# A change to a kernel

A Trainium2 kernel in raw Bass for eight cores. Each change is traced through the code before it is run; then its result is given, and at the end why.

## The inputs

From the reference program:

~~~python
D_MODEL = 1024
BATCH = 2
SEQ = 8192
DEPTH = 1
MLA_HEADS = 8
MLA_Q_LORA = 256
MLA_KV_LORA = 128
MLA_NOPE_DIM = 64
MLA_ROPE_DIM = 32
MLA_V_DIM = 64
FOX_HEADS = 8
FOX_HEAD_DIM = 64
D_FF = 4 * D_MODEL
Q_BLOCK = 128
ROPE_THETA = 10000.0
NORM_EPS = 1e-6
MAX_POS_OFFSET = 1024
FORGET_BIAS_LO = 1.0
FORGET_BIAS_HI = 6.0
IN_SPLITS = (MLA_Q_LORA, MLA_KV_LORA, MLA_ROPE_DIM,
             FOX_HEADS * FOX_HEAD_DIM, FOX_HEADS * FOX_HEAD_DIM, FOX_HEADS * FOX_HEAD_DIM,
             FOX_HEADS, D_MODEL, D_MODEL)
D_IN = sum(IN_SPLITS)
FORGET_COL_START = sum(IN_SPLITS[:6])
kernel_name = "hybrid_mla_fox_gated_block"
def setup_inputs(seed: int = 0) -> dict:
    key = jax.random.key(seed)
    ks = jax.random.split(key, 20)
    L = DEPTH
    def w(k, shape, fan_in):
        return jax.random.normal(k, shape, jnp.float32) * fan_in ** -0.5
    def gain(k, shape):
        return 1.0 + 0.05 * jax.random.normal(k, shape, jnp.float32)
    x = jax.random.normal(ks[0], (BATCH, SEQ, D_MODEL), jnp.float32)
    offset = jax.random.randint(ks[1], (BATCH, 1), 0, MAX_POS_OFFSET, dtype=jnp.int32)
    positions = (offset + jnp.arange(SEQ, dtype=jnp.int32)[None, :]).astype(jnp.int32)
    b_in = 0.02 * jax.random.normal(ks[2], (L, D_IN), jnp.float32)
    forget_bias = jnp.linspace(FORGET_BIAS_LO, FORGET_BIAS_HI, FOX_HEADS, dtype=jnp.float32)
    b_in = b_in.at[:, FORGET_COL_START:FORGET_COL_START + FOX_HEADS].add(forget_bias)
    return {
        "x": x,
        "positions": positions,
        "ln_pre_mix": gain(ks[3], (L, D_MODEL)),
        "ln_post_mix": gain(ks[4], (L, D_MODEL)),
        "ln_pre_mlp": gain(ks[5], (L, D_MODEL)),
        "ln_post_mlp": gain(ks[6], (L, D_MODEL)),
        "w_in": w(ks[7], (L, D_MODEL, D_IN), D_MODEL),
        "b_in": b_in,
        "q_a_norm": gain(ks[8], (L, MLA_Q_LORA)),
        "w_uq": w(ks[9], (L, MLA_Q_LORA, MLA_HEADS * (MLA_NOPE_DIM + MLA_ROPE_DIM)), MLA_Q_LORA),
        "kv_a_norm": gain(ks[10], (L, MLA_KV_LORA)),
        "w_uk": w(ks[11], (L, MLA_KV_LORA, MLA_HEADS * MLA_NOPE_DIM), MLA_KV_LORA),
        "w_uv": w(ks[12], (L, MLA_KV_LORA, MLA_HEADS * MLA_V_DIM), MLA_KV_LORA),
        "w_o_mla": w(ks[13], (L, MLA_HEADS * MLA_V_DIM, D_MODEL), MLA_HEADS * MLA_V_DIM),
        "w_o_fox": w(ks[14], (L, FOX_HEADS * FOX_HEAD_DIM, D_MODEL), FOX_HEADS * FOX_HEAD_DIM),
        "w_out": w(ks[15], (L, D_MODEL, D_MODEL), D_MODEL),
        "w_ff1": w(ks[16], (L, D_MODEL, D_FF), D_MODEL),
        "w_ff2": w(ks[17], (L, D_FF, D_MODEL), D_FF),
    }
~~~

## The kernel

This version passes the check below. Parts that the changes do not touch are left out, as marked.

~~~python
# ... lines 1 to 3 stand in the diff
import ml_dtypes
import concourse.bass as bass
import concourse.mybir as mybir
from concourse.bass_utils import run_bass_kernel_spmd
F32 = mybir.dt.float32
BF16 = mybir.dt.bfloat16
I32 = mybir.dt.int32
AF = mybir.ActivationFunctionType
ALU = mybir.AluOpType
S = 8192
# ... lines 14 to 21 left out
ENGINES = ("pe", "act", "dve", "pool", "sp")
NKV, NVV, NQ, NPT, LAG = 3, 2, 3, 4, 2
STEPS = {"identf": 2, "vones": 2, "consts": 5, "norm_st": 3, "ck_rs": 2, "flog_a": 2, "flog_act": 2, "flog_b": 6,
         "fcum_ev": 4, "ropek": 2, "cq_st": 3, "qrope": 2, "W_st": 3, "h2_st": 3, "y_st": 2, "rope0": 6, "ropetab": 6,
         "gate_act": lambda k, h: 1 if k in (0, 3) else 3, "y_add": lambda j, t: 2 if (j, t) == (3, 3) else 1}
RING = {
# ... lines 28 to 36 left out
TRANSFERS = {"rowt_ld": 5, "pos_ld": 3, "bckr_ld": 2, "o_st": 2, "ot_ld": 3, "ones_st": 8, "gbcB_ld": 2, "kt_ld": 2, "wukv_ld": 2,
             "q_ld": lambda u: 1 if u // 2 % 8 < 4 else 2, "out_st": lambda j, t: 2 if (j, t) == (3, 3) else 1}
SHARED = {
    "setup_pool": ("identf", "onesm", "vones", "ones_rows", "ropetab"), "setup_dve": ("consts", "posf", "rope0", "colb_ev"), "sines": ("sin0", "sin_tab"),
    "emptied": ("tr_ev", "kproj_ev", "krotT_ev", "ukproj_ev", "uvproj_ev", "qfox_ev", "qfull_ev", "qT_ev", "h2T_ev"),
    "log_forget": ("flog_a", "flog_b"), "latents": ("ckn", "cqn"), "forget_split": ("fcum_ev", "fT_ev"), "forget_mm": ("fcum", "fT"),
    "x1_h2": ("W_mul", "h2_mul"), "latentsT": ("cknT", "cqT"), "latentsT_ev": ("cknT_ev", "cqT_ev"), "latent_rstd": ("ck_rs", "cq_st"),
# ... lines 44 to 60 stand in the diff
    if q < j:
        banks = [[(b, 0, 512, False)] for b in range(16 * q, 16 * q + 16)]
    else:
# ... lines 64 to 70 left out
GROUPS = []
for n_, (j_, pr_, q_, a_) in enumerate(PIECES):
    gs_ = piece_groups(j_, q_)
    for i_, b_ in enumerate(gs_):
# ... lines 75 to 81 left out
PIECES_TO = [sum(PIECES_OF[:j]) for j in range(5)]
def make_plan():
    P = Plan()
# ... lines 85 to 100 stand in the diff
    P.on("sp", 0, "gbcA_ld")
    for n in range(1, 4):
        P.on("sp", 0, "x_ld", n)
    P.on("sp", 0, "mask_ld")
    P.on("pool", 1, "wC_ld")
    for task in ("pos_ld", "rowt_ld", "bckr_ld", "tri_ld"):
# ... lines 107 to 109 left out
    for task in ("wfv_ld", "wukv_ld"):
# ... lines 111 to 174 left out
    def own(p, t):
# ... lines 176 to 204 left out
        for hf in range(2):
# ... lines 206 to 230 left out
    def pool_now(*task):
        return lambda: P.on("pool", 0, *task)
    def ones_rows():
# ... lines 234 to 239 left out
        for _ in range(n):
# ... lines 241 to 276 left out
    yl, marks = [], []
    qst = [q_steps(k) for k in range(4)]
    for p in range(16):
        mine = [(0.0, lambda t=t, p=p: own(p, t)) for t in range(4)]
# ... lines 281 to 284 left out
        end = qs[-1]
# ... lines 286 to 299 left out
    def load_piece(n):
        j, pr, q, a = PIECES[n]
        lag = max(0.0, earliest[0] - P.now)
# ... lines 303 to 307 left out
    def loads_upto(n, lim):
        while loaded[0] <= n and loaded[0] < lim:
            load_piece(loaded[0])
            loaded[0] += 1
    flying = []
# ... lines 313 to 319 stand in the diff
            P.on("dve", 250, "o_ev", u)
            P.on("sp", 1200, "o_st", u)
# ... lines 322 to 328 stand in the diff
            pv()
    def x_steps(j):
        return [(2 * sum(b[2] for bank in G[4] for b in bank) / 2.4, lambda g=g: x_step(g)) for g, G in enumerate(GROUPS) if G[0] == j]
    def merge(xs, ys, end=0.97, after_y=None):
        tx, ty = sum(c for c, _ in xs), sum(c for c, _ in ys)
        i = k = 0
        dx, dy = 0.0, 0.0
        while i < len(xs) or k < len(ys):
            if k == len(ys) and after_y is not None:
                after_y()
                after_y = None
            fx = 2.0 if i >= len(xs) else dx / (end * tx)
            fy = 3.0 if k >= len(ys) else dy / ty
            if fy <= fx:
                dy += ys[k][0]
                ys[k][1]()
                k += 1
            else:
                dx += xs[i][0]
                xs[i][1]()
                i += 1
    for _, step in yl[:marks[0]]:
        step()
    banks["list"] = [0, 1]
    early[0] = False
# ... lines 354 to 364 left out
    def load_ot(j, i):
        lag = 1500 if (j, i) == (3, 7) else 0
# ... lines 367 to 382 left out
        for hf in range(2):
# ... lines 384 to 396 left out
    def ot_steps(j):
        return [(0.4, lambda i=i: load_ot(j, i)) for i in range(8)]
    def post_steps(j):
        out = [(0.0, lambda: load_sg(j, 0)), (0.0, lambda: load_sg(j, 1))]
        out += [(1.9, lambda oc=oc: Yp(j, oc)) for oc in range(8)]
        for t in range(4):
# ... lines 403 to 425 stand in the diff
    xs3 = x_steps(3)
    n_p = len(xs3) // 8
    merge(xs3[:n_p * 7], ps, end=0.97)
    for k, (_, step) in enumerate(xs3[n_p * 7:]):
        step()
        if k % 3 == 2 and k >= 6 and len(ot3) > 1:
            ot3.pop(0)[1]()
    while flying:
        pv()
    for g in (len(GROUPS) - 2, len(GROUPS) - 1):
# ... lines 436 to 442 stand in the diff
        banks["list"], banks["i"] = lst, cnt[0]
# ... lines 444 to 452 stand in the diff
        P.on("sp", 0, "w2_ld", kc)
    for j in range(4):
        if j:
            for oc in range(32):
                FF1(j, oc, "pool" if oc % 2 else "dve")
        if j + 1 < 4:
            P.on("sp", 0, "h2_ld", j + 1)
        P.on("sp", 0, "x1_ld", j, 0)
        for t in range(4):
# ... lines 462 to 468 stand in the diff
            for hf in range(2):
                P.on("dve", 1800, "FF2_ev", j, t, hf)
            P.on("dve" if (j, t) == (3, 3) else "pool", 3500, "y_add", j, t)
            P.on("sp", 6000, "out_st", j, t)
    return P, ybank, first_users
class Marks:
    def __init__(self, orders):
        count, self.of, homes = {}, {}, {}
        for eng, order in orders.items():
            for task in order:
                homes.setdefault(SEM_OF.get(task[0], task[0]), set()).add(eng)
        for eng, order in orders.items():
            for task in order:
                name, ix = task[0], task[1:]
                sem, by = SEM_OF.get(name, name), STEPS.get(name, 1)
                if callable(by):
                    by = by(*ix)
                if is_dma(name):
                    sem = f"{name}{RING[name](*ix)}" if name in RING else name
                    by = TRANSFERS.get(name, 1)
                    by = 16 * (by(*ix) if callable(by) else by)
                elif len(homes[sem]) > 1:
                    sem = f"{sem}_{eng}"
                count[sem] = count.get(sem, 0) + by
                self.of[task] = (sem, count[sem])
        self.final = count
class Engine:
# ... lines 496 to 510 stand in the diff
        return nc.dram_tensor(name, list(shape), dt, kind="Internal")
    xb_h = din("xb", [S, D])
    xo_h = din("xo", [NOWN, D])
# ... lines 514 to 558 left out
    xb, xo, outp = xb_h.ap(), xo_h.ap(), out_h.ap()
    def bcast_rows(h, off, n):
        return bass.AP(h, off, [[0, 128], [1, n]])
    es0, esX, esY, esM, esP, esR, esT = [contextlib.ExitStack() for _ in range(7)]
# ... lines 563 to 577 stand in the diff
        SP = [es0.enter_context(nc.psum_tensor(f"sp{k}", [128, 1024], F32)) for k in range(2)]
        OA = [es0.enter_context(nc.psum_tensor(f"oa{k}", [128, 512], F32)) for k in range(2)]
        YB = [es0.enter_context(nc.psum_tensor(f"yb{k}", [128, 512], F32)) for k in range(2)]
# ... lines 581 to 589 left out
        identf = sb(es0, "identf", [128, 128], F32)
# ... lines 591 to 621 left out
        posf = sb(esY, "posf", [128, 80], F32)
        rc = sb(esY, "rc", [128, 64], F32)
        triU = sb(esY, "triU", [128, 128], F32)
        onesm = sb(esY, "onesm", [128, 128], F32)
# ... lines 626 to 629 left out
        vst = sb(esY, "vst", [128, 4, 520], BF16)
        vmst = sb(esY, "vmst", [128, 4, 520], BF16)
        ckr = sb(esY, "ckr", [128, 4, 168], F32)
        ckn = sb(esY, "ckn", [128, 4, 128], BF16)
# ... lines 634 to 647 left out
        cqn = sb(esY, "cqn", [128, 4, 256], BF16)
# ... lines 649 to 658 left out
        Y_TASKS = ("norm_st", "norm_mul", "tr", "tr_ev", "ckr", "ckr_ev", "ck_sq", "ck_rs", "ckn", "flog_a", "flog_act", "flog_b", "ropek",
# ... lines 660 to 667 left out
        otm = sb(esP, "otm", [128, 2, 4, 512], BF16)
# ... lines 669 to 674 left out
        xo_t = sb(esP, "xo_t", [128, D], F32)
# ... lines 676 to 712 left out
        def st_y(t):
            return stat[:, 48 + 4 * (t % 2):52 + 4 * (t % 2)]
        GATE_ORDER = [(k, h) for k in (1, 2, 3, 0) for h in range(8)]
# ... lines 716 to 723 stand in the diff
            def mm8(out, lhsT, rhs, task):
                for fc in range(8):
# ... lines 726 to 731 stand in the diff
                if name == "colb":
                    pe.wait_ge(*done("rowt_ld"))
                    pe.wait_ge(*done("identf"))
                    e.matmul(yf(*task)[:, 0:NROW], lhsT=bass.AP(qtmp, 0, [[512, NROW], [1, 128]]), rhs=identf[0:NROW, 0:NROW], start=True, stop=True).then_inc(*signal(*task))
                elif name == "tr":
                    n, = ix
                    pe.wait_ge(*done("norm_mul", n))
                    pe.wait_ge(*done("consts"))
# ... lines 740 to 742 left out
                elif name == "ckr":
                    p, t = ix
                    pe.wait_ge(*done("tr_ev", 4 * p + t))
                    pe.wait_ge(*done("wC_ld"))
                    mm8(yf(*task)[:, 0:168], lambda fc: hT[:, p % 2, fc, t * 128:(t + 1) * 128], lambda fc: wC[:, fc, :], task)
                elif name == "kproj":
                    p, m = ix
                    for t in range(4):
                        pe.wait_ge(*done("tr_ev", 4 * p + t))
                    pe.wait_ge(*done("wfk_ld", m))
                    mm8(yf(*task), lambda fc: wfk[:, m, fc, :], lambda fc: hT[:, p % 2, fc, :], task)
                elif name == "vproj":
                    p, t = ix
                    pe.wait_ge(*done("tr_ev", 4 * p + t))
# ... lines 757 to 812 left out
                elif name == "qfull":
                    k, t, hf = ix
# ... lines 815 to 835 left out
                elif name == "qk":
                    g, = ix
                    j, pr, q, a, grp, first, last, n = GROUPS[g]
# ... lines 839 to 861 left out
                elif name == "pv":
                    g, = ix
                    j, pr, q, a, grp, first, last, n = GROUPS[g]
# ... lines 865 to 884 left out
                elif name == "W":
                    j, t, hf = ix
# ... lines 887 to 900 left out
                elif name == "FF2":
                    j, t, hf = ix
# ... lines 903 to 909 left out
        def evacuate(eng, e, task):
# ... lines 911 to 952 left out
            elif name == "qfull_ev":
                k, t, hf = ix
                if 4 * k + t:
                    eng.wait_ge(*done("qrope", *prev4(k, t, 1)))
                    eng.wait_ge(*done("qb_cp", *prev4(k, t, 1)))
                if t == 0 and k >= 2:
                    eng.wait_ge(*done("gate_act", k - 1, 7))
                dst, src = qf[:, hf * 384:(hf + 1) * 384], yf(*mm)[:, 0:384]
            elif name == "qT_ev":
                k, t = ix
                if 4 * k + t:
                    eng.wait_ge(*done("qm_st", *prev4(k, t, 1)))
                dst, src = qmst[:], yh(*mm)[0:96, :].rearrange("p (h t) -> p h t", h=8)
            elif name == "h2T_ev":
                j, t = ix
                if j:
                    eng.wait_ge(*done("H2_st", j - 1))
# ... lines 970 to 972 left out
            elif e is nc.scalar:
                i = e.activation(out=dst, in_=src, func=AF.Copy)
            elif bias is not None:
                i = e.tensor_scalar(out=dst, in0=src, scalar1=bias, scalar2=None, op0=ALU.add)
# ... lines 977 to 984 stand in the diff
                e.activation(out=st[:, 3:4], in_=st[:, 0:1], func=AF.Ln, scale=1.0 / n_feat, bias=cst[:, 0:1]).then_inc(*signal(*task))
# ... lines 986 to 991 stand in the diff
                    e.dma_start(out=posi[:, 64:80], in_=poso_h.ap()).then_inc(*signal(*task))
                    e.dma_start(out=rc[:], in_=ropec_h.ap()).then_inc(*signal(*task))
                elif name == "rowt_ld":
                    for r0, C_, h_, off in colv.values():
# ... lines 996 to 1001 left out
                elif name == "bfv_ld":
                    act.wait_ge(*done("x_ld", 3))
# ... lines 1004 to 1006 left out
                elif name == "sin0":
                    act.wait_ge(*done("rope0"))
                    e.activation(out=csb[:, 0], in_=csb[:, 0], func=AF.Sin).then_inc(*signal(*task))
                elif name == "sin_tab":
                    act.wait_ge(*done("ropetab", 3))
                    e.activation(out=tabs, in_=tabs, func=AF.Sin).then_inc(*signal(*task))
                elif name == "norm_st":
                    n, = ix
                    act.wait_ge(*done("x_ld", n))
# ... lines 1016 to 1066 left out
                elif name == "exp":
                    g, = ix
                    grp, pr = GROUPS[g][4], GROUPS[g][1]
# ... lines 1070 to 1083 left out
                elif name == "h2_st":
                    j, t = ix
                    act.wait_ge(*done("W_add", j, t))
# ... lines 1087 to 1091 left out
                elif name == "FF1_ev":
                    j, oc = ix
                    act.wait_ge(*done("FF1", j, oc))
                    if 32 * j + oc >= 2:
                        act.wait_ge(*done("sq", *divmod(32 * j + oc - 2, 32)))
                    e.activation(out=rl[:, oc % 2, :], in_=yf("FF1", j, oc), func=AF.Relu).then_inc(*signal(*task))
                elif name == "y_sq":
                    j, t, hf = ix
                    act.wait_ge(*done("FF2", j, t, hf))
                    if hf == 0 and 4 * j + t >= 2:
                        act.wait_ge(*done("FF2_ev", *prev4(j, t, 2), 1))
                    e.activation(out=junk2[:, hf * 512:(hf + 1) * 512], in_=yf("FF2", j, t, hf), func=AF.Square,
                                 accum_out=st_y(t)[:, hf:hf + 1]).then_inc(*signal(*task))
                elif name == "y_st":
                    j, t = ix
                    act.wait_ge(*done("y_sum", j, t))
# ... lines 1108 to 1116 stand in the diff
                    e.memset(cst[:, 0:1], EPS)
                    e.memset(cst[:, 1:2], 1.0).then_inc(*signal(*task))
                    e.tensor_copy(out=ident[:], in_=identf[:]).then_inc(*signal(*task))
                    e.tensor_copy(out=IE[:, 0:128], in_=identf[:]).then_inc(*signal(*task))
                    e.tensor_scalar(out=IE[:, 128:160], in0=identf[:, 0:32], scalar1=-1.0, scalar2=None, op0=ALU.mult).then_inc(*signal(*task))
                    e.memset(Rt[:], 0.0).then_inc(*signal(*task))
                elif name == "posf":
                    dve.wait_ge(*done("pos_ld"))
                    e.tensor_copy(out=posf[:], in_=posi[:]).then_inc(*signal(*task))
# ... lines 1126 to 1128 left out
                elif name == "rope0":
                    dve.wait_ge(*done("posf"))
                    rope_angles(e, dve, csb[:, 0].rearrange("p n f -> p (n f)"), big[:, 4096:5120].bitcast(F32), 0, task)
                elif name == "norm_mul":
                    n, = ix
                    dve.wait_ge(*done("norm_st", n))
                    dve.wait_ge(*done("gbcA_ld"))
# ... lines 1136 to 1260 left out
                elif name == "gate_ev":
                    k, gi = ix
                    hf = gi % 2
# ... lines 1264 to 1285 left out
                elif name == "rden":
                    j, i_ = ix
                    dve.wait_ge(*done("den_ld", j, i_))
                    e.reciprocal(out=den[:, i_, :], in_=den[:, i_, :]).then_inc(*signal(*task))
                elif name == "otm":
                    j, i_ = ix
# ... lines 1292 to 1302 left out
                elif name == "W_ev":
                    j, t, hf = ix
# ... lines 1305 to 1327 left out
                elif name == "FF2_ev":
                    j, t, hf = ix
# ... lines 1330 to 1333 left out
                    e.scalar_tensor_tensor(out=yo[:, t % 2, hf * 512:(hf + 1) * 512], in0=yf("FF2", j, t, hf), scalar=st_y(t)[:, 2:3],
                                           in1=gbcC[:, hf * 512:(hf + 1) * 512], op0=ALU.mult, op1=ALU.mult).then_inc(*signal(*task))
# ... lines 1336 to 1344 left out
        def rope_angles(e, eng, dst, kq, n0, task):
# ... lines 1346 to 1348 left out
            eng.wait_ge(*done(*task, left=5))
            e.tensor_tensor(out=a3, in0=a3, in1=bass.AP(rc, 32, [[64, 128], [0, 16], [1, 32]]), op=ALU.add).then_inc(*signal(*task))
            eng.wait_ge(*done(*task, left=4))
            e.tensor_scalar(out=kq, in0=dst, scalar1=float(1.0 / (2 * PI)), scalar2=MAGIC, op0=ALU.mult, op1=ALU.add).then_inc(*signal(*task))
            eng.wait_ge(*done(*task, left=3))
            e.tensor_scalar(out=kq, in0=kq, scalar1=-MAGIC, scalar2=float(-2 * PI), op0=ALU.add, op1=ALU.mult).then_inc(*signal(*task))
            eng.wait_ge(*done(*task, left=2))
            e.tensor_tensor(out=dst, in0=dst, in1=kq, op=ALU.add).then_inc(*signal(*task))
            eng.wait_ge(*done(*task, left=1))
            e.tensor_scalar(out=dst, in0=dst, scalar1=-PI, scalar2=PI, op0=ALU.max, op1=ALU.min).then_inc(*signal(*task))
        def square(e, eng, task):
            j, oc = task[1:]
            eng.wait_ge(*done("FF1_ev", j, oc))
            if j:
                eng.wait_ge(*done("FF2", j - 1, 3, 1))
            else:
# ... lines 1365 to 1373 stand in the diff
                    pool.wait_ge(*done(*task, left=1))
                    e.affine_select(out=identf[:], in_=identf[:], pattern=[[-1, 128]], compare_op=ALU.not_equal, fill=1.0, base=0,
                                    channel_multiplier=1).then_inc(*signal(*task))
                elif name == "onesm":
                    e.memset(onesm[:], 1.0).then_inc(*signal(*task))
# ... lines 1379 to 1385 left out
                elif name == "wfk_ld":
                    m, = ix
                    if m:
                        pool.wait_ge(*done("x_ld", m))
# ... lines 1390 to 1407 left out
                elif name == "wo_ld":
                    i_, = ix
# ... lines 1410 to 1413 left out
                elif name == "wout_ld":
                    kc, = ix
# ... lines 1416 to 1418 left out
                elif name == "ff1_ld":
                    kc, = ix
# ... lines 1421 to 1423 left out
                elif name == "ff2_cast":
                    i_, = ix
# ... lines 1426 to 1465 left out
                elif name == "qb_cp":
                    k, t = ix
                    pool.wait_ge(*done("qfull_ev", k, t, 0))
                    pool.wait_ge(*done("qfull_ev", k, t, 1))
# ... lines 1470 to 1473 left out
                elif name == "mg":
                    j, oc = ix
                    pool.wait_ge(*done("Y_ev", j, oc, 1))
# ... lines 1477 to 1479 left out
                elif name == "W_add":
                    j, t = ix
                    pool.wait_ge(*done("W_mul", j, t))
                    pool.wait_ge(*done("xo_ld", j, t))
# ... lines 1484 to 1486 left out
                elif name == "y_add":
                    j, t = ix
                    pool.wait_ge(*done("FF2_ev", j, t, 1))
                    pool.wait_ge(*done("x1_ld", j, t))
# ... lines 1491 to 1499 stand in the diff
                    if n >= 4:
                        sp.wait_ge(*done("norm_mul", n - 4))
                    e.dma_start(out=xt[:, n % 4, :], in_=xb[n * 128:(n + 1) * 128, :]).then_inc(*signal(*task))
                elif name == "gbcA_ld":
# ... lines 1504 to 1506 left out
                elif name == "tab_st":
                    k, = ix
                    sp.wait_ge(*done("sin_tab"))
                    e.dma_start(out=TAB[k], in_=tabs[:, k * 512:(k + 1) * 512]).then_inc(*signal(*task))
                elif name == "rope_ld":
                    k, = ix
                    sp.wait_ge(*done("tab_st", 3))
                    if k >= 2:
                        sp.wait_ge(*done("ropek", 4 * k - 5))
                    e.dma_start(out=csb[:, k % 2].rearrange("p n f -> p (n f)"), in_=TAB[k - 1]).then_inc(*signal(*task))
                elif name == "ropeo_ld":
                    sp.wait_ge(*done("tab_st", 3))
                    e.dma_start(out=cso[:].rearrange("p n f -> p (n f)"), in_=TAB[3]).then_inc(*signal(*task))
                elif name == "ones_st":
                    sp.wait_ge(*done("ones_rows"))
# ... lines 1522 to 1593 left out
                elif name == "kt_ld":
                    n, = ix
                    j, pr, q, a = PIECES[n]
                    h, s, cols = 2 * (pr % 4) + a, n % NKV, slice(q * 2048, (q + 1) * 2048)
# ... lines 1598 to 1606 left out
                    else:
# ... lines 1608 to 1611 left out
                        e.dma_start(out=KT[0:64, s, :], in_=KTf[h * 64:(h + 1) * 64, cols]).then_inc(*signal(*task))
                        e.dma_start(out=KT[64:70, s, :], in_=bass.AP(KFX, h * S + q * 2048, [[8 * S, 6], [1, 2048]])).then_inc(*signal(*task))
                elif name == "vv_ld":
                    i_, = ix
                    j, pr, q, a = PIECES[2 * i_]
                    if i_ >= NVV:
                        sp.wait_ge(*done("pv", GROUP_END[2 * (i_ - NVV) + 1]))
                    sp.wait_ge(*done("vm_st" if pr < 4 else "vf_st", 4 * q + 3))
                    e.dma_start(out=VV[:, i_ % NVV, :], in_=(Vm if pr < 4 else Vf)[pr % 4, :, q * 2080:(q + 1) * 2080]).then_inc(*signal(*task))
                elif name == "o_st":
                    u, = ix
                    j, mixer, h = u // 16, u // 8 % 2, u % 8
                    sp.wait_ge(*done("o_ev", u))
                    e.dma_start(out=OT[mixer, h * 64:(h + 1) * 64, j * 512:(j + 1) * 512], in_=osb[0:64, u % 2, :]).then_inc(*signal(*task))
                    e.dma_start(out=DEN.ap()[j, u % 16:u % 16 + 1, :], in_=osb[64:65, u % 2, :]).then_inc(*signal(*task))
                elif name == "gbcB_ld":
                    for sem, value in final(*Y_TASKS):
                        sp.wait_ge(sem, value)
                    e.dma_start(out=gbcB[:, 0, :], in_=bcast_rows(g_post_mix_h, 0, D)).then_inc(*signal(*task))
                    e.dma_start(out=gbcB[:, 1, :], in_=bcast_rows(g_pre_mlp_h, 0, D)).then_inc(*signal(*task))
                elif name == "den_ld":
                    j, i_ = ix
                    for sem, value in final(*Y_TASKS):
                        sp.wait_ge(sem, value)
# ... lines 1636 to 1647 stand in the diff
                    n = 8 * j + i_
                    if n >= 2:
                        sp.wait_ge(*done("otm", *divmod(n - 2, 8)))
                    sp.wait_ge(*done("rdn_st", j, i_))
                    e.dma_start(out=otu[:, i_ % 2, :], in_=OT[i_ // 4, i_ % 4 * 128:(i_ % 4 + 1) * 128, j * 512:(j + 1) * 512]).then_inc(*signal(*task))
                    for hh in range(2):
                        e.dma_start(out=rbc[64 * hh:64 * hh + 64, i_ % 2, :], in_=bass.AP(RDN, (2 * n + hh) * 512, [[0, 64], [1, 512]])).then_inc(*signal(*task))
                elif name == "sg_ld":
                    j, oc = ix
                    for sem, value in final(*Y_TASKS):
                        sp.wait_ge(sem, value)
                    if 8 * j + oc >= 2:
                        sp.wait_ge(*done("Y_ev", *divmod(8 * j + oc - 2, 8), 1))
# ... lines 1661 to 1666 stand in the diff
                    e.dma_start(out=xo_t[:], in_=xo[r0:r0 + 128, :]).then_inc(*signal(*task))
                elif name == "x1_st":
                    j, t = ix
                    r0 = j * 512 + t * 128
                    sp.wait_ge(*done("W_add", j, t))
                    e.dma_start(out=X1[r0:r0 + 128, :], in_=x1t[:, t % 2, :]).then_inc(*signal(*task))
                elif name == "H2_st":
                    j, = ix
                    for t in range(4):
                        sp.wait_ge(*done("h2T_ev", j, t))
                    e.dma_start(out=H2T[j].rearrange("p (c t) -> p c t", c=8), in_=h2st[:]).then_inc(*signal(*task))
                elif name == "h2_ld":
                    j, = ix
                    sp.wait_ge(*done("H2_st", j))
                    if j:
                        sp.wait_ge(*done("FF1", j - 1, 31))
                    e.dma_start(out=h2T[:], in_=H2T[j].rearrange("p (c t) -> p c t", c=8)).then_inc(*signal(*task))
                elif name == "gbcC_ld":
                    for sem, value in final(*P_TASKS):
                        sp.wait_ge(sem, value)
                    e.dma_start(out=gbcC[:], in_=bcast_rows(g_post_mlp_h, 0, D)).then_inc(*signal(*task))
                elif name == "w2_ld":
                    kc, = ix
                    sp.wait_ge(*done("ff2_cast", 31))
# ... lines 1691 to 1694 left out
                    else:
                        for sem, value in final(*P_TASKS):
                            sp.wait_ge(sem, value)
                    e.dma_start(out=w2(kc), in_=FF2b[:, kc * D:(kc + 1) * D]).then_inc(*signal(*task))
                elif name == "x1_ld":
                    j, t = ix
                    for sem, value in final(*P_TASKS):
                        sp.wait_ge(sem, value)
                    r0 = j * 512 + t * 128
                    sp.wait_ge(*done("x1_st", j, t))
                    if 4 * j + t >= 2:
                        sp.wait_ge(*done("y_add", *prev4(j, t, 2)))
                    e.dma_start(out=x1l[:, t % 2, :], in_=X1[r0:r0 + 128, :]).then_inc(*signal(*task))
                elif name == "out_st":
                    j, t = ix
                    r0 = j * 512 + t * 128
                    if (j, t) == (3, 3):
                        for hf in range(2):
                            hs = slice(hf * 512, (hf + 1) * 512)
                            sp.wait_ge(*done("y_add", j, t, left=1 - hf))
                            e.dma_start(out=outp[r0:r0 + 128, hs], in_=yo[:, t % 2, hs]).then_inc(*signal(*task))
                    else:
                        sp.wait_ge(*done("y_add", j, t))
# ... lines 1718 to 1742 stand in the diff
    return np.concatenate([own, np.setdiff1d(np.arange(128), own)])
def _host_consts(g):
    q = 32 * g + np.arange(32)
# ... lines 1746 to 1805 left out
~~~

## The check

Each version is built for the chip and then run in the instruction-level simulator with its race detector on. The run must end, and the outputs must be finite and agree with the reference within bounds. A version can fail by a data race, a semaphore race, a deadlock, NaN or inf, wrong values, a read of memory that it has not written, or a refusal by the build. The simulator fills memory that was never written with NaN and refuses most reads of bytes that still belong to an earlier tile. The race detector takes semaphore waits and drains, with what follows from them, as order. Queue order serves between TensorE's matmuls and transposes, except in the row-tile case below; on another engine it does not order a compute instruction's write after an earlier compute instruction's read, whatever the distance. It also counts as data races, when nothing orders them, two engines on one PSUM bank and 32-partition quadrant, reads included; two matmuls from different row tiles of one tiling mode into one bank and quadrant; and two Pool instructions in which different Q7 cores both read or both write the same 16 partitions, the cores being counted from each operand's start partition. A wait on an engine's compute instruction covers its earlier compute instructions. Most reads of SBUF or PSUM bytes last written under another tensor's name are refused, padding included.

## Change 1, to the kernel above

~~~diff
--- before.py
+++ after.py
@@ -1,3 +1,4 @@
+import collections
 import contextlib
 import itertools
 import numpy as np
@@ -44,17 +45,104 @@
     "rstd": ("W_st", "h2_st", "y_st"), "up_mm": ("ukproj", "uvproj"),
 }
 SEM_OF = {name: sem for sem, names in SHARED.items() for name in names}
+NS = {"identf": 500, "consts": 1500, "onesm": 250, "vones": 3800, "ones_rows": 1800, "posf": 300, "rope0": 5000, "ropetab": 8000, "sin0": 2000, "sin_tab": 3300,
+      "colb_ev": 300, "norm_st": 1750, "norm_mul": 1280, "ckr_ev": 330, "ck_sq": 500, "ck_rs": 650, "ckn": 1400, "flog_a": 550, "flog_act": 700,
+      "flog_b": 1900, "ropek": 2500, "vproj_ev": 693, "cknT_ev": 480, "fcum_ev": 1000, "fT_ev": 610, "own": 411, "cq_ev": 420, "cq_st": 1250, "cqn": 351,
+      "cqT_ev": 690, "qrope": 2200, "qb_cp": 710, "gate_ev": 751, "gate_fin": 694, "o_ev": 683, "rden": 203, "otm": 745, "Y_ev": 690, "mg": 1264,
+      "W_ev": 690, "W_st": 1800, "W_mul": 1283, "W_add": 2408, "h2_st": 1800, "h2_mul": 1283, "FF1_ev": 597, "y_sq": 790, "y_sum": 160, "y_st": 650,
+      "FF2_ev": 746, "tr_ev": 690, "kproj_ev": 750, "krotT_ev": 412, "ukproj_ev": 686, "uvproj_ev": 687, "qfox_ev": 750, "qfull_ev": 552, "qT_ev": 690,
+      "h2T_ev": 690, "gate_act": lambda k, h: 1050 if k in (0, 3) else 3500, "exp": lambda g: 130 + 0.87 * sum(b[2] for bank in GROUPS[g][4] for b in bank)}
+NS_ACT = {"tr_ev": 1020, "kproj_ev": 690, "krotT_ev": 590, "ukproj_ev": 600, "uvproj_ev": 600, "qfox_ev": 680, "qfull_ev": 492, "qT_ev": 1020, "h2T_ev": 1020}
+KB = {"x_ld": 512, "gbcA_ld": 512, "mask_ld": 16, "pos_ld": 80, "rowt_ld": 16, "bckr_ld": 80, "tri_ld": 64, "wC_ld": 672, "wfk_ld": 512, "wfv_ld": 2048, "wukv_ld": 512,
+      "bfv_ld": 256, "bcq_ld": 128, "wcq_ld": 1024, "wfq_ld": 512, "wuq_ld": 768, "wg_ld": 512, "wo_ld": 512, "wout_ld": 512, "ff1_ld": 2048, "ff2_cast": 768,
+      "kf_st": 128, "ku_st": 128, "vf_st": 520, "vm_st": 520, "kr_st": 32, "kfx_st": 24, "qfx_st": 24, "qf_st": 128, "qm_st": 192, "sg_st": 256, "ho_st": 1024,
+      "ho_ld": 1024, "tab_st": 256, "rope_ld": 256, "ropeo_ld": 256, "ones_st": 200, "kt_ld": 384, "vv_ld": 520, "q_ld": 96, "o_st": 130, "den_ld": 4, "rdn_st": 4,
+      "ot_ld": 512, "sg_ld": 256, "gbcB_ld": 1024, "xo_ld": 512, "x1_st": 512, "H2_st": 1024, "h2_ld": 1024, "gbcC_ld": 512, "w2_ld": 256, "x1_ld": 512, "out_st": 512}
 class Plan:
     def __init__(self):
         self.now = 0.0
-        self.tasks = {e: [] for e in ENGINES}
-    def pe(self, cost, *task):
-        self.tasks["pe"].append((self.now, len(self.tasks["pe"]), task))
+        self.tasks = []
+    def pe(self, cost, *task, stream="y"):
+        self.tasks.append((self.now, "pe " + stream, task, cost))
         self.now += cost
     def on(self, eng, lag, *task):
-        self.tasks[eng].append((self.now + lag, len(self.tasks[eng]), task))
-    def order(self, eng):
-        return [task for _, _, task in sorted(self.tasks[eng])]
+        name, ix = task[0], task[1:]
+        cost = NS.get(name, 0)
+        if name == "sq":
+            cost = 513 if eng == "dve" else 1060
+        elif name == "y_add":
+            cost = 1400 if eng == "dve" else 2350
+        self.tasks.append((self.now + lag, eng, task, cost(*ix) if callable(cost) else cost))
+    def walk(self, eng):
+        mine = {"pe": ("pe x", "pe y"), "dve": ("dve", "any")}.get(eng, (eng,))
+        return [task for _, e, task, _ in self.tasks if e in mine]
+    def orders(self, needs):
+        by_name, left, waiting = {}, {}, {}
+        for _, _, task, _ in self.tasks:
+            by_name.setdefault(task[0], []).append(task)
+            left[task] = 0
+        groups = {n for ns in needs.values() for n in ns if n[0] == "all"}
+        for gr in groups:
+            left[gr] = 0
+            for name in gr[1:]:
+                for task in by_name[name]:
+                    waiting.setdefault(task, []).append(gr)
+                    left[gr] += 1
+        for task, ns in needs.items():
+            for n in set(ns):
+                if n != task:
+                    waiting.setdefault(n, []).append(task)
+                    left[task] += 1
+        line, heads = {}, {}
+        for k, (t, e, task, cost) in enumerate(self.tasks):
+            line.setdefault((e, "" if e[:2] == "pe" else task[0]), collections.deque()).append((t, k, task, cost))
+        users = {"pe": ("pe x", "pe y"), "act": ("act", "any"), "dve": ("dve", "any"), "pool": ("pool",), "sp": ("sp",)}
+        lines = {e: [line[x] for x in line if x[0] in u] for e, u in users.items()}
+        kind = {id(line[x]): x[0] for x in line}
+        order, free, wire = {e: [] for e in ENGINES}, {e: 0.0 for e in ENGINES}, {e: 0.0 for e in ENGINES}
+        now, events, count, seq = 0.0, [], 0, 0
+        self.begun, self.ended = {}, {}
+        while count < len(self.tasks):
+            for e in ENGINES:
+                if free[e] > now:
+                    continue
+                best = None
+                for q in lines[e]:
+                    if q and left[q[0][2]] == 0 and (best is None or q[0] < best[0]):
+                        best = q
+                if best is None:
+                    continue
+                t, k, task, cost = best.popleft()
+                order[e].append(task)
+                self.begun[task] = now
+                if e == "act" and kind[id(best)] == "any":
+                    cost = NS_ACT[task[0]]
+                seq += 1
+                if is_dma(task[0]):
+                    free[e] = now + (550 if e == "pool" else 60)
+                    wire[e] = max(wire[e], now) + KB[task[0]] * (8.0 if e == "pool" else 4.0)
+                    end = wire[e] + 1800
+                else:
+                    free[e] = now + cost
+                    end = free[e] + 80
+                events += [(free[e], seq, None), (end, seq, task)]
+            assert events, [q[0][2] for e in lines for q in lines[e] if q]
+            now = min(x[0] for x in events)
+            past = sorted((x for x in events if x[0] <= now), key=lambda x: x[:2])
+            events = [x for x in events if x[0] > now]
+            for t, _, task in past:
+                if task is None:
+                    continue
+                self.ended[task] = t
+                count += 1
+                ended = [task]
+                while ended:
+                    for n in waiting.get(ended.pop(), ()):
+                        left[n] -= 1
+                        if left[n] == 0 and n[0] == "all":
+                            ended.append(n)
+        self.length = now
+        return order
 def is_dma(name):
     return name.endswith(("_ld", "_st", "_cast")) and name not in ("norm_st", "cq_st", "W_st", "h2_st", "y_st")
 def piece_groups(j, q):
@@ -85,16 +173,14 @@
     ybank, last_user = {}, {}
     banks = {"list": list(range(8)), "i": -1}
     early = [True]
-    n_ev = [0]
-    def y(cost, *task):
+    def y(cost, *task, stream="y"):
         banks["i"] += 1
         b = banks["list"][banks["i"] % len(banks["list"])]
         ybank[task] = (b, last_user.get(b))
         last_user[b] = task
-        P.pe(cost, *task)
+        P.pe(cost, *task, stream=stream)
     def ev(*task):
-        n_ev[0] += 1
-        P.on("act" if early[0] and n_ev[0] % 3 == 0 else "dve", 250, *task)
+        P.on("any" if early[0] else "dve", 250, *task)
     P.on("pool", 0, "identf")
     P.on("dve", 0, "consts")
     P.on("sp", 0, "x_ld", 0)
@@ -313,7 +399,7 @@
     def pv():
         g = flying.pop(0)
         j, pr, q, a, grp, first, last, n = GROUPS[g]
-        P.pe(sum(b[2] for bank in grp for b in bank) / 2.4, "pv", g)
+        P.pe(sum(b[2] for bank in grp for b in bank) / 2.4, "pv", g, stream="x")
         loads_upto(n + NKV - 1, limit[0])
         if last:
             u = (j * 8 + pr) * 2 + a
@@ -322,7 +408,7 @@
     def x_step(g):
         cols = sum(b[2] for bank in GROUPS[g][4] for b in bank)
         loads_upto(GROUPS[g][7], len(PIECES))
-        P.pe(cols / 2.4, "qk", g)
+        P.pe(cols / 2.4, "qk", g, stream="x")
         P.on("act", 200, "exp", g)
         flying.append(g)
         if len(flying) > LAG:
@@ -403,23 +489,19 @@
             out.append((3.7, lambda t=t: W(j, t)))
             if t:
                 out.append((0.6, lambda t=t: WB(j, t - 1)))
-        if j == 3:
-            out.append((14.0, pause))
         out.append((0.6, lambda: WB(j, 3)))
         return out
     def post_ahead(j):
         a = post_steps(j)
         return a[:10] + (ot_steps(j + 1) if j < 2 else []) + a[10:]
-    def pause():
-        pass
     ps = []
     for j in range(3):
-        ps_j = ([(2.5, pause)] + ot_steps(0) + [(2.5, pause)] if j == 0 else []) + post_ahead(j)
+        ps_j = (ot_steps(0) if j == 0 else []) + post_ahead(j)
         if j == 0:
             for kc in range(8):
-                ps_j.insert(13 + 2 * kc, (1.0, pool_now("wout_ld", kc)))
+                ps_j.insert(11 + 2 * kc, (1.0, pool_now("wout_ld", kc)))
         for kc in range((1, 3, 4)[j]):
-            ps_j.insert((38 if j == 0 else 5) + 3 * kc, (0.0, pool_now("ff1_ld", (0, 1, 4)[j] + kc)))
+            ps_j.insert((36 if j == 0 else 5) + 3 * kc, (0.0, pool_now("ff1_ld", (0, 1, 4)[j] + kc)))
         ps += ps_j
     ps.append((0.0, lambda: P.on("sp", 0, "h2_ld", 0)))
     ot3 = ot_steps(3)
@@ -436,7 +518,7 @@
         last_user[2 + 2 * (g % 2)] = last_user[3 + 2 * (g % 2)] = ("qk", g)
     last_user[6], last_user[7] = ("unit", 62), ("unit", 63)
     def FF1(j, oc, sq):
-        y(1750, "FF1", j, oc)
+        y(1750, "FF1", j, oc, stream="x")
         P.on("act", 250, "FF1_ev", j, oc)
         P.on(sq, 1000, "sq", j, oc)
     def with_banks(lst, cnt, step):
@@ -444,9 +526,9 @@
         step()
         cnt[0] = banks["i"]
     cnt_p, cnt_f = [-1], [-1]
-    sp_ = [(c, lambda f=f: with_banks([0, 1, 6, 7], cnt_p, f)) for c, f in ot3 + [(14.0, pause)] + post_steps(3)]
+    sp_ = [(c, lambda f=f: with_banks([0, 1, 6, 7], cnt_p, f)) for c, f in ot3 + post_steps(3)]
     sf_ = [(1.75, lambda oc=oc: with_banks([2, 3, 4, 5], cnt_f, lambda: FF1(0, oc, "pool" if oc % 4 == 3 else "dve"))) for oc in range(32)]
-    merge(sf_, sp_, end=0.7)
+    merge(sf_, sp_, end=0.5)
     banks["list"] = list(range(8))
     P.on("sp", 0, "gbcC_ld")
     for kc in range(32):
@@ -462,7 +544,7 @@
             if t + 1 < 4:
                 P.on("sp", 0, "x1_ld", j, t + 1)
             for hf in range(2):
-                y(6950, "FF2", j, t, hf)
+                y(6950, "FF2", j, t, hf, stream="x")
                 P.on("act", 250, "y_sq", j, t, hf)
             P.on("dve", 1100, "y_sum", j, t)
             P.on("act", 1200, "y_st", j, t)
@@ -496,15 +578,30 @@
     def __init__(self, e):
         self.e = e
         self.seen = {}
+    def begin(self, task):
+        pass
     def wait_ge(self, sem, value):
         if self.seen.get(sem.name, 0) < value:
             self.e.wait_ge(sem, value)
             self.seen[sem.name] = value
+class Rehearsal(Engine):
+    def __init__(self, needs):
+        self.needs, self.task = needs, None
+    def begin(self, task):
+        self.task = task
+        if task is not None:
+            self.needs.setdefault(task, [])
+    def wait_ge(self, sem, value):
+        if self.task is not None:
+            self.needs[self.task].append(sem)
+    def nothing(self, *args, **kwargs):
+        return self
+    matmul = transpose = activation = tensor_copy = tensor_tensor = tensor_scalar = scalar_tensor_tensor = nothing
+    reciprocal = memset = affine_select = dma_start = then_inc = nothing
 def build_program(dbg=False):
     nc = bass.Bass("TRN2", target_bir_lowering=False)
     plan, ybank, first_users = make_plan()
-    order = {e: plan.order(e) for e in ENGINES}
-    marks = Marks(order)
+    order = {e: plan.walk(e) for e in ENGINES}
     def din(name, shape, dt=F32):
         return nc.dram_tensor(name, list(shape), dt, kind="ExternalInput")
     def dscr(name, shape, dt):
@@ -563,15 +660,21 @@
     def sb(es, name, shape, dt, side="left"):
         return es.enter_context(nc.sbuf_tensor(name, list(shape), dt, side=side))
     with es0:
-        S_ = {name: es0.enter_context(nc.semaphore(name)) for name in sorted(marks.final)}
+        S_, marks_of = {}, {}
         def done(*task, left=0):
-            sem, value = marks.of[task]
+            if not marks_of:
+                return task, 0
+            sem, value = marks_of[task]
             return S_[sem], value - left
         def signal(*task):
-            return S_[marks.of[task][0]], 16 if is_dma(task[0]) else 1
+            if not marks_of:
+                return task, 0
+            return S_[marks_of[task][0]], 16 if is_dma(task[0]) else 1
         def final(*names):
+            if not marks_of:
+                return [(("all",) + names, 0)]
             ends = {}
-            for task, (sem, value) in marks.of.items():
+            for task, (sem, value) in marks_of.items():
                 if task[0] in names:
                     ends[sem] = max(ends.get(sem, 0), value)
             return [(S_[sem], value) for sem, value in ends.items()]
@@ -716,8 +819,7 @@
         GATE_NO = {kh: i for i, kh in enumerate(GATE_ORDER)}
         def prev4(a, b, back):
             return divmod(4 * a + b - back, 4)
-        def tensor(e):
-            pe = Engine(e)
+        def tensor(e, pe):
             def bank(*task):
                 if ybank[task][1] is not None:
                     pe.wait_ge(*freed(ybank[task][1]))
@@ -726,6 +828,7 @@
                     i = e.matmul(out, lhsT=lhsT(fc), rhs=rhs(fc), start=(fc == 0), stop=(fc == 7))
                 i.then_inc(*signal(*task))
             for task in order["pe"]:
+                pe.begin(task)
                 name, ix = task[0], task[1:]
                 if name in ybank_names:
                     bank(*task)
@@ -977,8 +1080,7 @@
             else:
                 i = e.tensor_copy(out=dst, in_=src)
             i.then_inc(*signal(*task))
-        def scalar(e):
-            act = Engine(e)
+        def scalar(e, act):
             def rstd(st, n_feat, task):
                 act.wait_ge(*done(*task, left=2))
                 act.wait_ge(*done("consts"))
@@ -986,6 +1088,7 @@
                 act.wait_ge(*done(*task, left=1))
                 e.activation(out=st[:, 2:3], in_=st[:, 3:4], func=AF.Exp, scale=-0.5).then_inc(*signal(*task))
             for task in order["act"]:
+                act.begin(task)
                 name, ix = task[0], task[1:]
                 if name == "pos_ld":
                     e.dma_start(out=posi[:, 0:64], in_=posb_h.ap()).then_inc(*signal(*task))
@@ -1108,9 +1211,9 @@
                     rstd(st_y(t), D, task)
                 else:
                     evacuate(act, e, task)
-        def vector(e):
-            dve = Engine(e)
+        def vector(e, dve):
             for task in order["dve"]:
+                dve.begin(task)
                 name, ix = task[0], task[1:]
                 if name == "consts":
                     dve.wait_ge(*done("identf"))
@@ -1365,9 +1468,9 @@
                 for sem, value in final(*X_TASKS):
                     eng.wait_ge(sem, value)
             e.tensor_tensor(out=aT[:, oc, :], in0=rl[:, oc % 2, :], in1=rl[:, oc % 2, :], op=ALU.mult).then_inc(*signal(*task))
-        def gpsimd(e):
-            pool = Engine(e)
+        def gpsimd(e, pool):
             for task in order["pool"]:
+                pool.begin(task)
                 name, ix = task[0], task[1:]
                 if name == "identf":
                     e.memset(identf[:], 0.0).then_inc(*signal(*task))
@@ -1491,9 +1594,9 @@
                     e.tensor_tensor(out=yo[:, t % 2, :], in0=yo[:, t % 2, :], in1=x1l[:, t % 2, :], op=ALU.add).then_inc(*signal(*task))
                 else:
                     raise ValueError(task)
-        def sync(e):
-            sp = Engine(e)
+        def sync(e, sp):
             for task in order["sp"]:
+                sp.begin(task)
                 name, ix = task[0], task[1:]
                 if name == "x_ld":
                     n, = ix
@@ -1636,12 +1739,16 @@
                     n = 8 * j + i_
                     if j:
                         sp.wait_ge(*done("rdn_st", j - 1, i_))
+                    if n >= 4:
+                        sp.wait_ge(*done("rden", *divmod(n - 4, 8)))
                     sp.wait_ge(*done("o_st", 2 * n))
                     sp.wait_ge(*done("o_st", 2 * n + 1))
                     e.dma_start(out=den[:, i_, :], in_=bass.AP(DEN, n * 1024, [[8, 128], [1, 8]])).then_inc(*signal(*task))
                 elif name == "rdn_st":
                     j, i_ = ix
                     sp.wait_ge(*done("rden", j, i_))
+                    if 8 * j + i_ >= 4:
+                        sp.wait_ge(*done("otm", *divmod(8 * j + i_ - 4, 8)))
                     e.dma_start(out=bass.AP(RDN, (8 * j + i_) * 1024, [[8, 128], [1, 8]]), in_=den[:, i_, :]).then_inc(*signal(*task))
                 elif name == "ot_ld":
                     j, i_ = ix
@@ -1661,6 +1768,8 @@
                     e.dma_start(out=sgt[:, oc % 2], in_=SG[:, oc, :, j * 512:(j + 1) * 512].rearrange("m p x -> p m x")).then_inc(*signal(*task))
                 elif name == "xo_ld":
                     j, t = ix
+                    for sem, value in final(*Y_TASKS):
+                        sp.wait_ge(sem, value)
                     if 4 * j + t:
                         sp.wait_ge(*done("W_add", *prev4(j, t, 1)))
                     r0 = j * 512 + t * 128
@@ -1718,25 +1827,34 @@
                         e.dma_start(out=outp[r0:r0 + 128, :], in_=yo[:, t % 2, :]).then_inc(*signal(*task))
                 else:
                     raise ValueError(task)
+            sp.begin(None)
             for sem, value in final("out_st"):
                 sp.wait_ge(sem, value)
         ybank_names = {task[0] for task in ybank}
+        needs = {}
+        for program in (tensor, scalar, vector, gpsimd, sync):
+            silent = Rehearsal(needs)
+            program(silent, silent)
+        order.update(plan.orders(needs))
+        marks = Marks(order)
+        S_.update((name, es0.enter_context(nc.semaphore(name))) for name in sorted(marks.final))
+        marks_of.update(marks.of)
         with nc.Block() as block:
             @block.sync
             def _(e):
-                sync(e)
+                sync(e, Engine(e))
             @block.tensor
             def _(e):
-                tensor(e)
+                tensor(e, Engine(e))
             @block.scalar
             def _(e):
-                scalar(e)
+                scalar(e, Engine(e))
             @block.vector
             def _(e):
-                vector(e)
+                vector(e, Engine(e))
             @block.gpsimd
             def _(e):
-                gpsimd(e)
+                gpsimd(e, Engine(e))
     return nc
 def _perm(g):
     own = 32 * g + np.arange(32)
~~~

### Trace

1. Hunks in order.
   - `import collections`.
   - Cost tables `NS`, `NS_ACT` and `KB`. `Plan` now keeps one task list; `walk` gives plan order per engine, and `orders` list-schedules it.
   - `y` and `P.pe` gain `stream`; `ev` files early evacuations under "any".
   - `pv`, `qk`, `FF1` and `FF2` go on stream x. The `pause` entries go, and one `merge` has `end=0.5`.
   - `Rehearsal` records waits. `done`, `signal` and `final` return task names until `marks_of` is filled.
   - The five programs take an `Engine` argument and call `begin`.
   - New waits: `den_ld` on `rden` n-4, `rdn_st` on `otm` n-4, `xo_ld` on the final Y marks.
   - Programs run silently, then orders, marks and semaphores are made, then the block is emitted.

2. Rehearsal mechanics. `done(*task, left=..)` gives `(task, 0)`, so `wait_ge` appends the awaited task. Does a self-wait such as `done(*task, left=5)` in `rope_angles` block its own task? `if n != task` drops it. `final` gives one `("all",)+names` item, which `orders` turns into a counter over `by_name`. `then_inc(*signal(*task))` meets `nothing`, which returns self, so chains hold. `sp.begin(None)` stops the tail wait from being charged to the last store. Every builder method printed (`matmul`, `activation`, `tensor_copy`, `tensor_tensor`, `tensor_scalar`, `scalar_tensor_tensor`, `reciprocal`, `memset`, `affine_select`, `dma_start`) is stubbed. Methods used only on left-out lines cannot be checked.

3. Can the scheduler break? Queue entries are `(t, k, task, cost)` with k unique, so comparison ends at k. A zero-cost task makes an event at `now`, which is consumed in the same round. The deques live in `line`, so `kind[id(best)]` stays valid. Printed DMA names such as `x_ld`, `ff2_cast`, `ropeo_ld`, `gbcC_ld` and `out_st` all have `KB` entries. All nine names of the "emptied" group have `NS_ACT` entries.

4. Deadlock? A task is issued only when `left` is 0, that is, after every recorded need has ended. The same waits are then emitted in that issue order. A mark for n also demands earlier increments of its semaphore on that engine, and those were issued earlier still. The schedule is a topological order, so no cycle arises.

5. Semaphore values. `Marks(order)` runs after the reordering. For the shared "emptied" group, act and dve both appear in `homes`, so the semaphores become emptied_act and emptied_dve, each counted in its own engine's order. `latents` (ckn, cqn) may interleave differently, but the values follow the new order. `S_` is filled before emission and `marks_of` with it.

6. Per-name order. `line` is keyed by `(e, task[0])`, so `x_ld` 0, 1, 2, … keep order, as do the halves of `Y_ev`. `mg` waits only `Y_ev(j, oc, 1)`; half 0 is earlier in the same line, so the wait still covers it. For "any" names the split can send `tr_ev` 0 to act and 1 to dve: `kproj` waits all four t, and `qb_cp` waits both `qfull_ev` halves. For these "any" names no printed reader relies on one evacuation covering another.

7. PE streams. x and y are each FIFO but now interleave freely. Bank handover: `bank` waits `freed(ybank[task][1])`. In the tail, y uses [0,1,6,7] and FF1 of block 0 uses [2,3,4,5]. Post-3 tasks could run ahead into bank 6 while unit 62 accumulates there? `last_user[6], last_user[7] = ("unit", 62), ("unit", 63)` puts a freed wait there. Banks 2 to 5 were handed over from the last two `qk` groups in the same way. `pv` accumulation stays in order inside x.

8. Can FF2 in stream x overtake the last W in stream y, and y_sq write `junk2` over phase-P bytes? FF2 contracts over all 32 `w2_ld` chunks, and the printed else branch of `w2_ld` waits `final(*P_TASKS)`. FF2's own waits are on left-out lines 903 to 909, but a correct read needs every chunk. FF1 of block 1 lies behind FF2 of block 0 in x, so it cannot slip ahead.

9. aT of block 0 over phase-X bytes: `square` waits `final(*X_TASKS)` for j = 0, and `FF2(j-1,3,1)` afterwards. FF1 remains behind every pv because both are stream x.

10. DMA rings. The Trainium skill's DMA page warns that two transfers in flight on one semaphore let a wait pass early. `den_ld` n = 4 now waits `rden` 0, which itself waits `den_ld` 0; n = 17 waits `rden` 13; n = 31 waits `rden` 27. `rdn_st` 4 waits `otm` 0, which follows `ot_ld` 0, which waits `rdn_st` 0. Cycle? `otm` n-4 needs nothing of n, so none. If the ring depth on left-out lines is 4 or more, each slot is clean. `ot_ld` waits `otm` n-2, `sg_ld` waits `Y_ev` n-2, `x_ld` waits `norm_mul` n-4, `x1_ld` waits `y_add` n-2. These are in the code, not in the queue order.

11. Phase P memory over Y. `xo_t` is in `esP`; with a reordered SP queue `xo_ld` 0 had no printed Y wait, and the new `final(*Y_TASKS)` loop supplies it. `den_ld`, `gbcB_ld` and `sg_ld` carry the same loop; `ot_ld` follows through `rdn_st`. Engine writes such as `otm` and `mg` follow those loads.

12. DRAM order. `den_ld` waits `o_st` 2n and 2n+1, whose DEN rows are those at offset n*1024. `vv_ld` waits the store 4q+3; coverage of 4q to 4q+2 depends on the staging waits of `vst`, whose lines are left out. Store order by name is kept.

13. `rope_ld` k = 2 waits `ropek` 3, k = 4 would wait 11: chunk k-2 ends at 4k-5. `tab_st` 3 is awaited explicitly.

14. Engine choice of evacuations. On act, `e.activation(... AF.Copy)` reads PSUM; the old code already gave every third early evacuation to act, so the branch is legal. The biased case on act lies on left-out lines.

15. PSUM collisions: `y_sq` (act) and `FF2_ev` (dve) read one bank. `FF2_ev` uses `st_y` column 2, the last result of `y_st`, which follows both `y_sq` through `y_sum`. Its explicit wait is on left-out lines; the data need it.

16. Weighing. No printed fault remains. The main residue is a hidden reuse that leaned on the old order between differently named tasks, which would show as a data or semaphore race. The riskiest new access is `xo_ld` writing `xo_t` early, closed by the `final(*Y_TASKS)` loop. The forecast is a pass.

Verdict before the run: it passes the check (chance of passing: 71 in 100).

### Result

The version passed the check. It also gave the right result on a Trainium2 chip.

## Why change 1 passed

A near version failed with a data race:

~~~text
RaceCondition: Single-core race (core 0)
WRITE(xo_t) without proper synchronization with prior op WRITE(vst) which is Pool instruction #13, but this WRITE is only synchronized with Pool instructions through #4. The current op is SDMA packets on HWDGE queue of SP (qSPDynamicHW) engines 0,1,2,3,4,5,6,7,8,9,10,11,12,13,14,15 (#6 on engine 0).
Prior Instruction I-25319 :  PL Memset out=[dt.bfloat16@vst_set:[[2080, 128], [1, 2080]]] mode=Const constant=16256  update:S[setup_pool]++1
[cut]
~~~

From that version to this one:

~~~diff
--- before.py
+++ after.py
@@ -529,5 +529,5 @@
     sp_ = [(c, lambda f=f: with_banks([0, 1, 6, 7], cnt_p, f)) for c, f in ot3 + post_steps(3)]
     sf_ = [(1.75, lambda oc=oc: with_banks([2, 3, 4, 5], cnt_f, lambda: FF1(0, oc, "pool" if oc % 4 == 3 else "dve"))) for oc in range(32)]
-    merge(sf_, sp_, end=0.7)
+    merge(sf_, sp_, end=0.5)
     banks["list"] = list(range(8))
     P.on("sp", 0, "gbcC_ld")
@@ -1769,4 +1769,6 @@
                 elif name == "xo_ld":
                     j, t = ix
+                    for sem, value in final(*Y_TASKS):
+                        sp.wait_ge(sem, value)
                     if 4 * j + t:
                         sp.wait_ge(*done("W_add", *prev4(j, t, 1)))
~~~

The change replaces orders sorted by planned time with `orders`, which issues a task once every wait recorded by `Rehearsal` has ended. A dependency between tasks of different names that only the old queue position supplied can therefore be lost. The place where this could most easily break is the SP queue. `xo_ld` 0 writes `xo_t`, a phase-P tensor opened in `esP`, and its only earlier wait was `W_add` of a previous tile, which does not exist for the first one. With no needs it is ready at the start.

The near version shows this. `WRITE(xo_t)` was not ordered after `WRITE(vst)`, a Pool memset that signals `setup_pool`; the write was ordered after Pool instructions only through #4, the memset being #13. The message names both tensors, and the transfer is only #6 on its DMA engine, so it left very early. The version shown adds `for sem, value in final(*Y_TASKS): sp.wait_ge(sem, value)` to `xo_ld`, which is both a recorded need for the scheduler and an emitted wait.

The kernel before the change lacked that line as well. There the fixed SP order, in which loads such as `gbcB_ld` carry the same loop and hold the queue, is likely what protected `xo_t`.

The deciding rule comes from the code and the message: beyond the list order within one task name on a queue and within each TensorE stream, the scheduler keeps only orders that a wait states. The `merge` value alters planned times and adds no wait.

The trace in hindsight. The forecast was right. Step 11 decided it: it saw that `xo_ld` 0 "had no printed Y wait" before and that the `final(*Y_TASKS)` loop supplies one, which is the very fault of the near version. Step 4 rightly closed deadlock, since issue follows recorded needs. 

Steps 8, 10, 12, 14 and 15 rested partly on left-out lines: the waits of `FF2`, the ring depths, the staging of `vst`, the biased evacuations and the waits of `FF2_ev`. The pass settles those for the check's run, and the right result on the chip agrees with it. The doubt in step 16 about another hidden reuse met no report.

To carry over. When a fixed issue order gives way to a scheduler that knows only recorded waits, list each task whose first instance has no wait, such as the first load into memory reused from an earlier phase, and look for an explicit wait on that memory's former users.
